# A change to a kernel

A Trainium2 kernel in raw Bass. Each change is traced through the code before it is run; then its result is given, and at the end why.

## The inputs

From the reference program:

~~~python
D_MODEL = 1024
BATCH = 1
SEQ = 256
DEPTH = 2
CTX_LEN = 256
GRID_W = 64
HEAD_DIM = 64
D_MIX = D_MODEL
SSD_WIDTH = 3 * D_MIX // 8
SSD_HEADS = SSD_WIDTH // HEAD_DIM
SSD_GROUPS = 2
SSD_STATE = 64
SSD_CHUNK = 128
HYENA_WIDTH = D_MIX // 4
HYENA_ORDER = 2
HYENA_BANDS = 16
HYENA_POS_DIM = 1 + 2 * HYENA_BANDS
HYENA_FILTER_HIDDEN = 64
MLSTM_WIDTH = D_MIX - SSD_WIDTH - HYENA_WIDTH
MLSTM_HEADS = MLSTM_WIDTH // HEAD_DIM
MLSTM_CHUNK = 128
SHORT_CONV = 3
N_GROUPS = 4
EXPERTS_PER_GROUP = 8
N_EXPERTS = N_GROUPS * EXPERTS_PER_GROUP
TOP_K_IN_GROUP = 2
EXPERT_HIDDEN = 256
N_MOD = 6
EPS = 1e-6
SSD_CONV_CH = SSD_WIDTH + 2 * SSD_GROUPS * SSD_STATE
IN_SIZES = (SSD_WIDTH, SSD_CONV_CH, 2 * SSD_HEADS, (HYENA_ORDER + 1) * HYENA_WIDTH,
            2 * MLSTM_WIDTH, MLSTM_WIDTH, MLSTM_WIDTH, 4 * MLSTM_HEADS)
IN_COLS = sum(IN_SIZES)
kernel_name = 'hybrid_ssd_hyena_mlstm_hmoe_dit'
~~~

The reference program's inputs, by name, type and shape:

~~~text
x: float32 [1, 256, 1024]
c: float32 [1, 1024]
ctx: float32 [1, 256, 1024]
c_ctx: float32 [1024]
w_mod: float32 [2, 1024, 6144]
b_mod: float32 [2, 6144]
norm1_w: float32 [2, 1024]
norm2_w: float32 [2, 1024]
w_in: float32 [2, 1024, 3364]
w_out: float32 [2, 1024, 1024]
ssd_conv_w: float32 [2, 3, 640]
ssd_conv_b: float32 [2, 640]
ssd_dt_bias: float32 [2, 2, 6]
ssd_a_log: float32 [2, 2, 6]
ssd_d: float32 [2, 6]
ssd_norm_w: float32 [2, 384]
hy_conv_w: float32 [2, 3, 768]
hy_conv_b: float32 [2, 768]
hy_pos_w1: float32 [2, 33, 64]
hy_pos_b1: float32 [2, 64]
hy_pos_w2: float32 [2, 64, 64]
hy_pos_b2: float32 [2, 64]
hy_pos_w3: float32 [2, 64, 1024]
hy_freq: float32 [2, 64]
hy_decay: float32 [2, 2, 2, 256]
hy_skip: float32 [2, 2, 256]
ml_conv_w: float32 [2, 3, 768]
ml_conv_b: float32 [2, 768]
ml_gate_b: float32 [2, 2, 2, 6]
ml_norm_w: float32 [2, 384]
grp_router_w: float32 [2, 1024, 4]
grp_router_b: float32 [2, 4]
exp_router_w: float32 [2, 1024, 32]
exp_router_b: float32 [2, 32]
moe_w_gate: float32 [2, 4, 8, 1024, 256]
moe_w_up: float32 [2, 4, 8, 1024, 256]
moe_w_down: float32 [2, 4, 8, 256, 1024]
final_norm_w: float32 [1024]
~~~

## The kernel

This version passes the check below. Parts that the changes do not touch are left out, as marked.

~~~python
from contextlib import ExitStack
import concourse.bass as bass
from concourse import mybir
import numpy as np
F32 = mybir.dt.float32
U32 = mybir.dt.uint32
I32 = mybir.dt.int32
BF16 = mybir.dt.bfloat16
ALU = mybir.AluOpType
ACT = mybir.ActivationFunctionType
AX = mybir.AxisListType
P = 128
D = 1024
KB = D // P
L = 256
DEPTH = 2
NT = 4
GRID_W = 64
ROWS = L // GRID_W
HD = 64
HEADS = 6
MIXW = HEADS * HD
# ... lines 23 to 26 left out
N_GROUPS, PER_GROUP = 4, 8
EXPERTS = N_GROUPS * PER_GROUP
EH = 256
EPS = 1e-6
COL_Z, COL_XBC, COL_DT = 0, MIXW, MIXW + SSD_CH
COL_HY = COL_DT + 2 * HEADS
COL_QK = COL_HY + 3 * HYW
COL_V = COL_QK + 2 * MIXW
COL_O = COL_V + MIXW
COL_G = COL_O + MIXW
NEG = -1.0e30
MAGIC = 12582912.0
# ... lines 39 to 44 stand in the diff
MOST_BLOCKS = -(-NT * P // ITEM_ROWS)
ITEMS = EXPERTS + MORE_ITEMS
EXTRA = (1, 0)
AHEAD = 3
FILTER_ITEMS = (8, 10, 12, 14, 15, 17)
INPROJ_MODS = 9
LAST_MOD_UNIT = 6
MOD_BUFFER = {0: 0, 1: 1, 3: 0, 4: 1, 2: 0, 5: 1}
# ... lines 53 to 56 left out
MIX_ORDER = ((0, 1, 3, 2), (3, 2))
MOD_SLOTS = 6 * D // 256
MOD_FIRST = range(2 * D // 256)
def mods_during(l):
    parts = [(l, n) for n in range(12, 20)]
    parts += [(l + 1, n) for n in MOD_FIRST] if l + 1 < DEPTH else []
    return parts + [(l, n) for n in range(8, 12)] + [(l, n) for n in range(20, 24)]
def mods_of_inproj(l):
    return mods_during(l)[:INPROJ_MODS]
def mods_of_unit(l, u):
    rest = mods_during(l)[INPROJ_MODS:]
    if u > LAST_MOD_UNIT:
        return []
    end = max(0, len(rest) - 2 * (LAST_MOD_UNIT - u))
# ... lines 71 to 76 stand in the diff
    def tick(self, sem, *names, by=1):
        self.count[sem] = self.count.get(sem, 0) + by
        for n in names:
            self.at[n] = (sem, self.count[sem])
        return by
    def due(self, name):
        assert self.first or name in self.at, name
        sem, value = self.at.get(name, ("dve_done", 1000))
        return self.sems[sem], value
def build(nc, A, out, at, first):
    tally = Tally(at, first)
    tick, due = tally.tick, tally.due
    with ExitStack() as ctx:
        def sb(name, cols, dt=F32):
            return ctx.enter_context(nc.sbuf_tensor(name, [P, cols], dt))
        def sem(name):
            tally.sems[name] = ctx.enter_context(nc.semaphore(name))
            return tally.sems[name]
        pe_done, act_done, dve_done = sem("pe_done"), sem("act_done"), sem("dve_done")
        cond_in = sem("cond_in")
        mod_bias_in, nw_in = sem("mod_bias_in"), [sem(f"nw{l}_in") for l in range(DEPTH)]
        dft_in = sem("dft_in")
# ... lines 99 to 105 stand in the diff
        pairs_in = [sem(f"pairs{t}_in") for t in range(NT)]
        pool_done = sem("pool_done")
        gate_bias_in = [[sem(f"gate_bias{l}{n}_in") for n in range(2)] for l in range(DEPTH)]
        more_pe = [sem(f"more_pe{l}") for l in range(DEPTH)]
        more_act = [sem(f"more_act{l}") for l in range(DEPTH)]
        more_dve = [sem(f"more_dve{l}") for l in range(DEPTH)]
        more_rows_in = [sem(f"more_rows{l}_in") for l in range(DEPTH)]
        more_rows_out = [sem(f"more_rows{l}_out") for l in range(DEPTH)]
        more_weights = [sem(f"more_weights{l}_in") for l in range(DEPTH)]
        h2_rows = nc.dram_tensor("h2_rows", (NT * P, D), F32).ap()
        pair_rows = nc.dram_tensor("pair_rows", (MOST_PAIRS, D), F32).ap()
        banks = [ctx.enter_context(nc.psum_tensor(f"bank{b}", [P, 512], F32)) for b in range(BANKS)]
# ... lines 118 to 121 left out
        keep = sb("keep", 4 * P)
        dftc = sb("dftc", 2 * L)
        dfts = sb("dfts", 2 * L)
        dftn = sb("dftn", 2 * 2 * P)
        invc = sb("invc", 2 * L)
        invs = sb("invs", 2 * L)
# ... lines 128 to 148 left out
        hT = sb("hT", KB * 4 * P)
# ... lines 150 to 153 left out
        xbc = sb("xbc", 5 * 512)
        qkT = sb("qkT", 6 * 512)
        hyT = sb("hyT", 6 * 512)
        zotok = sb("zotok", 2 * NT * MIXW)
        ztok, otok = zotok[:, 0:NT * MIXW], zotok[:, NT * MIXW:]
        vaug = sb("vaug", NT * HEADS * 65)
        big = sb("big", 9 * 512)
        hfilt = sb("hfilt", 5 * 512)
        xtok = sb("xtok", NT * 512)
        ktok = sb("ktok", NT * MIXW)
        ysum = sb("ysum", NT * MIXW)
        hsum = sb("hsum", NT * MIXW)
        ring = sb("ring", SLOTS * 2048)
# ... lines 167 to 200 left out
        va_v = vaug[:, :].rearrange("p (t h c) -> p t h c", t=NT, h=HEADS)
# ... lines 202 to 211 left out
        U, SP, CUM, EX, ES, ND, MX, RL, RS = (big_v[:, r, :] for r in range(9))
# ... lines 213 to 224 left out
        fin, squares, attended = hT[:, 1536:1920], hT[:, 1920:2304], hfilt[:, 2048:2560]
# ... lines 226 to 232 left out
        item_hot = hyT[:, 2 * NT * P:2 * NT * (P + 2 * ITEMS)].rearrange("p (n v i) -> p n v i", n=2 * NT, v=2)
        weight_of = ztok[:, 0:48]
        token_of, pair_of = ztok[:, 64:64 + 48].bitcast(U32), ztok[:, 128:128 + 48].bitcast(U32)
        more_expert, more_flag = ztok[:, 192:192 + MORE_ITEMS].bitcast(I32), ztok[:, 208:209].bitcast(I32)
        rows_v = xn_v
        rowsT_v = qkT[:, 0:2 * KB * ITEM_ROWS].rearrange("p (u k n) -> p u k n", u=2, k=KB)
        sg_v = xbc[:, 0:2 * EH].rearrange("p (u n) -> p u n", u=2)
        hid_v = xbc[:, 512:512 + 2 * EH].rearrange("p (u n) -> p u n", u=2)
        hidT_v = xbc[:, 1024:1024 + 4 * ITEM_ROWS].rearrange("p (u f n) -> p u f n", u=2, f=2)
        res_v = hyT[:, 0:2 * D].rearrange("p (u n) -> p u n", u=2)
        two_v = [a.rearrange("p (y d) -> p y d", y=2) for a in (big[:, 0:2048], big[:, 2048:4096],
                                                              hT[:, 0:2048], hT[:, 2048:4096])]
        pair_v = [a.rearrange("p (k n) -> p k n", k=KB) for a in (ring[:, 0:4096], ring[:, 4096:8192], hT[:, :])]
        def first_mod(n):
            if n < 6:
                return pair_v[n // 2][:, :, 256 * (n % 2):256 * (n % 2) + 256]
# ... lines 249 to 254 stand in the diff
            return area.rearrange("p (k n) -> p k n", k=k)
        products = []
        loads = []
        held = {}
        block = ctx.enter_context(nc.Block())
        @block.sync
        def _(sp):
            def weight(name, src, k):
                s = len(loads) % SLOTS
                loads.append(name)
                at[("slot", name)] = s
                if s in held:
                    sp.wait_ge(*due(("used", held[s])))
                held[s] = name
                with nc.allow_non_contiguous_dma(reason="rows of a kilobyte"):
                    sp.dma_start(slot_v(s, k)[:, :, 0:src.shape[-1]], src).then_inc(
                        slot_in[s], tick(f"slot{s}_in", ("load", name), by=16))
            def fetch(group, dst, src):
                with nc.allow_non_contiguous_dma(reason="small parameters"):
                    sp.dma_start(dst, src).then_inc(tally.sems[group], tick(group, (group,), by=16))
            def norm_weights(l):
                fetch(f"nw{l}_in", nw_v[:, 0, :], A["norm1_w"][l].rearrange("(p k) -> p k", k=KB))
                fetch(f"nw{l}_in", nw_v[:, 1, :], A["norm2_w"][l].rearrange("(p k) -> p k", k=KB))
            def parameters(l):
                g = f"params{l}_in"
                if l == 0:
# ... lines 281 to 288 stand in the diff
                for name, n in (("ssd_conv_w", 15), ("ssd_conv_b", 5), ("hy_conv_w", 18), ("hy_conv_b", 6),
                                ("ml_conv_w", 18), ("ml_conv_b", 6), ("ssd_norm_w", 3), ("ml_norm_w", 3),
                                ("hy_skip", 4)):
                    src = A[name][l]
                    src = src.rearrange("w (b c) -> (w b) c", c=P) if len(src.shape) == 2 else \
                        src.rearrange("(b c) -> b c", c=P)
                    fetch(g, prow[r:r + n, :], src)
                    r += n
                for d in range(2):
                    fetch(g, gcolp[32 * d:32 * d + HEADS, 0:1], A["ssd_dt_bias"][l, d].unsqueeze(1))
                    fetch(g, gcolp[64 + 32 * d:64 + 32 * d + HEADS, 0:1], A["ml_gate_b"][l, d, 1].unsqueeze(1))
                    fetch(g, gcolp[64 + 32 * d:64 + 32 * d + HEADS, 1:2], A["ml_gate_b"][l, d, 0].unsqueeze(1))
                    fetch(g, gcolp[32 * d:32 * d + HEADS, 2:3], A["ssd_a_log"][l, d].unsqueeze(1))
                win = A["w_in"][l].rearrange("(p k) n -> p k n", k=KB)
                fetch(g, wgr_v[:, :, 0:12], win[:, :, COL_DT:COL_DT + 12])
                fetch(g, wgr_v[:, :, 12:36], win[:, :, COL_G:COL_G + 24])
                fetch(g, rw_v[:, :, 0:4], A["grp_router_w"][l].rearrange("(p k) n -> p k n", k=KB))
                fetch(g, rw_v[:, :, 4:36], A["exp_router_w"][l].rearrange("(p k) n -> p k n", k=KB))
# ... lines 307 to 314 stand in the diff
                    fetch(h, hcol[0:FH, c:c + 1], A[name][l].unsqueeze(1))
# ... lines 316 to 321 stand in the diff
            def modulation(l, n):
                wm = A["w_mod"][l].rearrange("(p k) n -> p k n", k=KB)
                weight(("mod", l, n), wm[:, :, 256 * n:256 * n + 256], KB)
            def first_pair(n):
                wm, s = A["w_mod"][0].rearrange("(p k) n -> p k n", k=KB), (0, 2, 4)[n]
                with nc.allow_non_contiguous_dma(reason="rows of two kilobytes"):
                    sp.dma_start(pair_v[n], wm[:, :, 512 * n:512 * n + 512]).then_inc(
                        slot_in[s], tick(f"slot{s}_in", ("load", ("mod", 0, 2 * n)), ("load", ("mod", 0, 2 * n + 1)), by=16))
                if s < SLOTS:
                    held[s] = held[s + 1] = ("mod", 0, 2 * n + 1)
            def first_single(n):
                wm = A["w_mod"][0].rearrange("(p k) n -> p k n", k=KB)
                with nc.allow_non_contiguous_dma(reason="rows of a kilobyte"):
                    sp.dma_start(first_mod(n), wm[:, :, 256 * n:256 * n + 256]).then_inc(
                        slot_in[n], tick(f"slot{n}_in", ("load", ("mod", 0, n)), by=16))
            for l in range(DEPTH):
                t0 = 0 if l == 0 else 2
                if l == 0:
# ... lines 340 to 346 stand in the diff
                        fetch("x_in", x_v[row::ROWS, 2:4, :],
                              A["x"][0, row * GRID_W:(row + 1) * GRID_W, :].rearrange("(t w) d -> w t d", t=2))
                    first_pair(1)
                    first_pair(2)
                    for name, t in (("dftc", dftc), ("dfts", dfts), ("dftn", dftn)):
                        fetch("dft_in", t[:, :], A["const_" + name])
                    first_single(6)
                    for layer in range(DEPTH):
                        fetch("mod_bias_in", bmod_v[:, layer], A["b_mod"][layer].rearrange("(m p k) -> p m k", m=6, k=KB))
                    norm_weights(0)
                    first_single(7)
                win = A["w_in"][l].rearrange("(p k) n -> p k n", k=KB)
                early = mods_of_inproj(l)
                for name, c0, n in (("hy", COL_HY, 768), ("qk", COL_QK, 768), ("xbc", COL_XBC, 640),
                                    ("v", COL_V, 384), ("z", COL_Z, 384), ("o", COL_O, 384)):
                    for q in range((n + 255) // 256):
                        w = min(256, n - 256 * q)
                        weight((name, l, q), win[:, :, c0 + 256 * q:c0 + 256 * q + w], KB)
                        if (l, name, q) == (0, "hy", 0):
                            parameters(0)
                        if (l, name, q) == (0, "hy", 1):
                            for const, t in (("gsel", gsel), ("mask", ysum[:, 1024:1024 + 2 * P]), ("keep", keep),
                                             ("iom", iom), ("invc", invc), ("invs", invs)):
# ... lines 370 to 375 stand in the diff
                for q in range(4):
                    weight(("wout", l, q), wo[:, :, 256 * q:256 * q + 256], KB)
# ... lines 378 to 413 stand in the diff
                for who in ("pe", "act", "dve"):
                    sp.wait_ge(*due(("end", who, l, "moe")))
                with sp.If(flag != 0):
                    with sp.Fori(0, MORE_ITEMS - EXTRA[l]) as i:
# ... lines 418 to 426 stand in the diff
                        sp.wait_ge(*due(("pairs written", l)))
                    sp.dma_start(two_v[t - t0], pair_rows.rearrange("(y t p) d -> t p y d", y=2, p=P)[t]).then_inc(
                        pairs_in[t], tick(f"pairs{t}_in", ("pairs", l, t), by=16))
            for t in range(2):
                sp.wait_ge(*due(("result", t)))
                for row in range(ROWS):
                    c0 = row * GRID_W + t * P // ROWS
                    sp.dma_start(out[0, c0:c0 + P // ROWS, :], xn_v[row::ROWS, t, :]).then_inc(out_written, 16)
            sp.wait_ge(out_written, 2 * ROWS * 16)
        @block.tensor
        def _(pe):
            def product(name):
                n = len(products)
                products.append(name)
                at[("bank", name)] = n % BANKS
# ... lines 442 to 449 left out
            def mm(o, a, b, s=True, e=True, **k):
                return nc.tensor.matmul(o, a, b, start=s, stop=e, **k)
            def slot(name, k):
                return slot_v(at[("slot", name)], k)
            def stage_end(l, stage):
                pe.drain().then_inc(pe_done, tick("pe_done", ("end", "pe", l, stage)))
                pe.wait_ge(*due(("end", "act", l, stage)))
                pe.wait_ge(*due(("end", "dve", l, stage)))
            def modulation(l, n):
                b = product(("mod", l, n))
                pe.wait_ge(*due(("load", ("mod", l, n))))
# ... lines 461 to 464 left out
                last.then_inc(pe_done, made(("mod", l, n), ("used", ("mod", l, n))))
# ... lines 466 to 472 left out
            def filter_step(l, n, parts=range(5)):
                if n == 0:
                    b = product(("hid1", l))
                    pe.wait_ge(*due((f"hidden{l}_in",)))
                    mm(b[0:FH, 0:L], w1[0:POS, :], feats[0:POS, :]).then_inc(pe_done, made(("hid1", l)))
                elif n == 1:
                    b = product(("hid2", l))
                    pe.wait_ge(*due(("sin", l, 0)))
                    mm(b[0:FH, 0:L], w2[0:FH, :], hid_c[0:FH, :]).then_inc(pe_done, made(("hid2", l)))
                elif n == 2:
                    pe.wait_ge(*due((f"taps{l}_in",)))
                    for t in range(2):
                        for e in range(2):
                            b = product(("taps", l, t, e))
                            pe.wait_ge(*due(("sin", l, 1)))
                            mm(b[:, :], hid_c[0:FH, t * P:(t + 1) * P], w3[0:FH, 512 * e:512 * e + 512]).then_inc(pe_done, made(("taps", l, t, e)))
                elif n == 3:
# ... lines 490 to 493 left out
                    last.then_inc(pe_done, made(("tap rows", l)))
                elif n == 4:
                    b = product(("tapsum", l))
                    pe.wait_ge(*due(("tap rows in", l)))
# ... lines 498 to 514 left out
            for l in range(DEPTH):
# ... lines 516 to 538 left out
                def small_columns():
                    b = product(("pcol", l))
                    pe.wait_ge(*due((f"params{l}_in",)))
# ... lines 542 to 544 left out
                for k in range(KB):
                    for s in range(2):
                        b = product(("h1", l, k, s))
                        pe.wait_ge(*due(("xn", l, 1)))
# ... lines 549 to 567 left out
                def gate_sums():
                    b = product(("gate sums", l))
                    pe.wait_ge(*due((f"params{l}_in",)))
# ... lines 571 to 574 left out
                def gates():
                    for y in range(2):
                        b = product(("gates", l, y))
                        pe.wait_ge(*due(("gate sums in", l)))
                        mm(b[:, :], gsel_v[:, y, :], t2).then_inc(pe_done, made(("gates", l, y)))
                def channel_major(name, blocks, q, lo):
                    pe.wait_ge(*due(("load", (name, l, q))))
                    w = slot((name, l, q), KB)
                    for i in range(min(2, blocks - 2 * q)):
# ... lines 584 to 589 left out
                        used = [("used", (name, l, q))] if blk == min(2 * q + 1, blocks - 1) else []
                        last.then_inc(pe_done, made((name, l, blk), *used))
# ... lines 592 to 594 left out
                def token_major(name, tiles):
                    pe.wait_ge(*due(("load", (name, l, 0))))
                    pe.wait_ge(*due(("load", (name, l, 1))))
                    for t in tiles:
# ... lines 599 to 604 left out
                        used = [("used", (name, l, q)) for q in range(2)] if t == NT - 1 else []
                        last.then_inc(pe_done, made((name, l, t), *used))
# ... lines 607 to 624 left out
                def hyena_back(o):
                    if l == 0:
                        pe.wait_ge(*due(("consts_in",)))
                    for c in range(2):
# ... lines 629 to 635 left out
                        last.then_inc(pe_done, made(("yt", l, o, c)))
                def tokens(c):
                    b = product(("xtok", l, c))
                    pe.wait_ge(*due(("xbc done", l)))
# ... lines 640 to 642 left out
                    last.then_inc(pe_done, made(("xtok", l, c)))
# ... lines 644 to 649 left out
                def scan_columns(c):
                    b = product(("cols", l, c))
                    pe.wait_ge(*due(("rows", l)))
# ... lines 653 to 655 left out
                def decay_columns():
                    b = product(("dcb", l))
                    pe.wait_ge(*due(("diag", l)))
                    mm(b[:, :], ones[:, :], MX).then_inc(pe_done, made(("dcb", l)))
# ... lines 660 to 692 left out
                def weights_of(u):
# ... lines 694 to 706 left out
                    for g in range(2):
                        b = product(("cb", l, u, g))
                        mm(b[:, 0:P], xbc_v[64 * g:64 * g + 64, 3, ck], xbc_v[64 * g:64 * g + 64, 4, ck]).then_inc(pe_done, made(("cb", l, u, g)))
# ... lines 710 to 715 left out
                def mixed(t):
# ... lines 717 to 723 left out
                    pe.wait_ge(*due(("ml out", l, t)))
# ... lines 725 to 728 left out
                def outputs_of(u):
                    i, d, c = units[u]
                    ck = slice(c * P, (c + 1) * P)
                    if c >= t0:
# ... lines 733 to 743 left out
                        last.then_inc(pe_done, made(("mn", l, u)))
                        if i > 0:
                            b = product(("yi", l, u))
                            pe.wait_ge(*due(("state", l, u - 2)))
                            mm(b[:, 0:384], xbc_v[:, 4, ck], sst_v[:, d, :]).then_inc(pe_done, made(("yi", l, u)))
# ... lines 749 to 751 left out
                            last.then_inc(pe_done, made(("mi", l, u)))
# ... lines 753 to 801 left out
                def out_quarter(t, half, q, b):
                    pe.wait_ge(*due(("load", ("wout", l, 2 * half + q))))
# ... lines 804 to 811 left out
                    if q:
                        used = [("used", ("wout", l, q)) for q in range(4)] if (t, half) == (order[-1], 1) else []
                        last.then_inc(pe_done, made(("out", l, t, half), *used))
                def normed_columns(t):
                    for half in range(2):
                        b = product(("h2", l, t, half))
                        pe.wait_ge(*due(("xn", l, 2, t)))
                        for k in range(4):
                            last = nc.tensor.transpose(b[:, k * P:(k + 1) * P], xn_v[:, t, 4 * half + k::KB], ident[:, :])
                        last.then_inc(pe_done, made(("h2", l, t, half)))
                def router(t):
# ... lines 823 to 827 left out
                    last.then_inc(pe_done, made(("router", l, t)))
                    for half in range(2):
# ... lines 830 to 833 left out
                        last.then_inc(pe_done, made(("h2 rows", l, t, half)))
# ... lines 835 to 863 left out
                pe.wait_ge(*due((f"route{l}_in",)))
                if l == 0:
                    pe.wait_ge(*due(("chosen", l, 0)))
# ... lines 867 to 870 left out
                pe.wait_ge(*due(("chosen", l, 2)))
                for t in range(2, NT):
                    last = rank_of(ranks, t)
                last.then_inc(pe_done, made(("rank", l)))
                b = product(("tables", l))
                combos = [y * NT + t for y in range(2) for t in range(t0, NT)]
                for n in combos:
                    pe.wait_ge(*due(("one-hot", l)))
                    last = mm(b[:, 0:2 * ITEMS], slot_hot[:, n, :], item_hot[:, n, :, :], n == combos[0], n == combos[-1])
                last.then_inc(pe_done, made(("tables", l)))
                stage_end(l, "router")
                R, items_now = ITEM_ROWS, EXPERTS + EXTRA[l]
                def gathered(j):
                    b = product(("gathered", l, j))
                    pe.wait_ge(*due(("rows", l, j)))
                    for k in range(KB):
                        last = nc.tensor.transpose(b[:, k * R:(k + 1) * R], rows_v[0:R, j % 4, k * P:(k + 1) * P],
                                                   ident[0:R, 0:R])
                    last.then_inc(pe_done, made(("gathered", l, j)))
                def gate_up(j):
                    keys = [("expert", l, 3 * j + y) for y in range(2)]
                    b = product(("gate up", l, j))
                    pe.wait_ge(*due(("rowsT", l, j)))
                    for key in keys:
# ... lines 895 to 908 stand in the diff
                    key = ("expert", l, 3 * j + 2)
# ... lines 910 to 920 stand in the diff
                    gate_up(j)
                    if j == 4:
                        gate_rows(1)
                    if j == 5:
                        pe.wait_ge(*due(("more table", l)))
                        flag = pe.value_load(more_flag[0:1, :], min_val=0, max_val=MORE_ITEMS)
                    if l + 1 < DEPTH and j in FILTER_ITEMS[:5]:
                        filter_step(l + 1, FILTER_ITEMS.index(j))
                    if l + 1 < DEPTH and 0 <= j - FILTER_ITEMS[5] < 5:
# ... lines 930 to 934 left out
                    hidden(j)
                down(items_now - 1)
                stage_end(l, "moe")
                with pe.If(flag != 0):
                    pe.nop().then_inc(more_pe[l], 1)
                    with pe.Fori(0, MORE_ITEMS - EXTRA[l]) as i:
                        pe.wait_ge(more_rows_in[l], i * 16 + 16)
                        for k in range(KB):
                            last = nc.tensor.transpose(banks[k // 4][:, k % 4 * P:(k % 4 + 1) * P],
                                                       rows_v[:, 3, k * P:(k + 1) * P], ident[:, :])
                        last.then_inc(more_pe[l], 1)
                        pe.wait_ge(more_dve[l], i * MORE_DVE + 2)
                        pe.wait_ge(more_weights[l], i * 48 + 48)
                        for k in range(KB):
                            for y in range(2):
                                last = mm(banks[2][R * y:R * y + R, 0:EH], rowsT_v[:, 0, k, :], slot_v(y, KB)[:, k, :],
                                          k == 0, k == KB - 1)
# ... lines 952 to 958 stand in the diff
                        for f in range(2):
                            for half in range(2):
                                last = mm(banks[4][R * half:R * half + R, :], hidT_v[:, 0, f, :],
                                          slot_v(2, 2)[:, f, 512 * half:512 * half + 512], f == 0, f == 1)
                        last.then_inc(more_pe[l], 1)
                    pe.wait_ge(more_dve[l], (MORE_ITEMS - EXTRA[l]) * MORE_DVE)
        def consumer(who, eng, sem_name):
            done = tally.sems[sem_name]
            def step(ins, *names):
                ins.then_inc(done, tick(sem_name, ("own", who), *names))
                eng.wait_ge(*due(("own", who)))
            def bank(name):
                return banks[at[("bank", name)]]
            def stage_end(l, stage):
                eng.drain().then_inc(done, tick(sem_name, ("end", who, l, stage)))
                for other in ("pe", "act", "dve"):
                    if other != who:
                        eng.wait_ge(*due(("end", other, l, stage)))
            return step, bank, stage_end
        @block.gpsimd
        def _(pool):
# ... lines 980 to 985 left out
            for l in range(DEPTH):
                t0 = 0 if l == 0 else 2
                for n in range(2):
                    m = 3 * n + 2
                    pool.wait_ge(*due(("modrow", l, 4 * m + 3)))
                    pool.dma_start(modrow(m)[2:3, :], A["b_mod"][l:l + 1, m * D:(m + 1) * D]).then_inc(
                        gate_bias_in[l][n], tick(f"gate_bias{l}{n}_in", ("gate bias", l, n), by=16))
                for t in MIX_ORDER[l]:
                    pool.wait_ge(*due(("h2 staged", l, t)))
                    pool.dma_start(h2_rows[t * P:(t + 1) * P, :], xn_v[:, t, :]).then_inc(
                        rows_out[t % 2], tick(f"rows{t % 2}_out", ("h2 written", l, t % 2), by=16))
                pool.wait_ge(*due(("h2 written", l, 0)))
                pool.wait_ge(*due(("h2 written", l, 1)))
                pool.wait_ge(*due(("item tables", l)))
                R, items_now = ITEM_ROWS, EXPERTS + EXTRA[l]
                def rows(j):
                    gather(rows_v[0:R, j % 4, :], token_of[0:R, j:j + 1]).then_inc(
# ... lines 1003 to 1005 left out
                for j in range(items_now):
# ... lines 1007 to 1010 left out
                    if j == 0:
                        pool.wait_ge(*due(("pair table", l)))
                    if j == 5:
                        pool.wait_ge(*due(("more table", l)))
# ... lines 1015 to 1017 left out
                    scatter(res_v[0:R, j % 2, :], pair_of[0:R, j:j + 1]).then_inc(
                        rows_out[j % 2], tick(f"rows{j % 2}_out", ("scattered", l, j), by=16))
                for u in range(2):
                    pool.wait_ge(rows_out[u], tally.count[f"rows{u}_out"])
                for u in range(4):
                    pool.wait_ge(rows_in[u], tally.count[f"rows{u}_in"])
                for who in ("pe", "act", "dve"):
                    pool.wait_ge(*due(("end", who, l, "moe")))
                with pool.If(flag != 0):
                    with pool.Fori(0, MORE_ITEMS - EXTRA[l]) as i:
# ... lines 1028 to 1030 left out
                        gather(rows_v[0:R, 3, :], index[0:R, 0:1]).then_inc(more_rows_in[l], 16)
# ... lines 1032 to 1034 left out
                        scatter(res_v[0:R, 0, :], index[0:R, 1:2]).then_inc(more_rows_out[l], 16)
                        pool.wait_ge(more_rows_out[l], i * 16 + 16)
                pool.drain().then_inc(pool_done, tick("pool_done", ("pairs written", l)))
        @block.scalar
        def _(act):
# ... lines 1040 to 1068 left out
            for l in range(DEPTH):
# ... lines 1070 to 1133 left out
                for blk in range(5):
                    a0 = n0 if blk == 4 else 0
                    act.wait_ge(*due(("conv", "xbc", l, blk)))
# ... lines 1137 to 1150 left out
                def tokens(c):
                    act.wait_ge(*due(("made", ("xtok", l, c))))
# ... lines 1153 to 1193 left out
                def segments(u):
# ... lines 1195 to 1197 left out
                    for m in range(2):
                        for j in range(2):
                            act.wait_ge(*due(("made", ("w", l, u, m, j))))
                            b = bank(("w", l, u, m, j))
                            if u >= 2 and units[u - 2][2] >= t0:
                                act.wait_ge(*due(("made", ("mn", l, u - 2))))
# ... lines 1204 to 1208 left out
                def gated_squares(t):
                    act.wait_ge(*due(("gated", l, t)))
# ... lines 1211 to 1282 left out
                for t in order:
                    act.wait_ge(*due(("x attended", l, t)))
# ... lines 1285 to 1288 left out
                    act.wait_ge(*due(("made", ("h2", l, t, 0))))
# ... lines 1290 to 1294 left out
                    for half in range(2):
                        act.wait_ge(*due(("made", ("h2 rows", l, t, half))))
# ... lines 1297 to 1303 left out
                R, items_now = ITEM_ROWS, EXPERTS + EXTRA[l]
# ... lines 1305 to 1310 left out
                for j in range(items_now):
# ... lines 1312 to 1315 left out
                    if j == 5:
                        gate_rows(1)
                        act.wait_ge(*due(("more table", l)))
# ... lines 1319 to 1325 left out
                with act.If(flag != 0):
                    with act.Fori(0, MORE_ITEMS - EXTRA[l]) as i:
                        act.wait_ge(more_pe[l], i * MORE_PRODUCTS + 3)
                        nc.scalar.activation(sg_v[0:R, 0, :], banks[2][0:R, 0:EH], ACT.Silu).then_inc(more_act[l], 1)
            t0 = 2
            for t in range(2, NT):
                act.wait_ge(*due(("x updated", DEPTH - 1, t)))
# ... lines 1333 to 1336 left out
        def _(dve):
# ... lines 1338 to 1371 left out
            def filter_step(l, n, parts=range(5)):
                if n < 2:
                    two_pi = 2 * np.pi
                    c1 = 6.28125
# ... lines 1376 to 1386 left out
                    if n:
                        dve.wait_ge(*due((f"taps{l}_in",)))
                        stt(decays, decays, -1.0, decays, MUL, MAX, ("decay", l))
                elif n == 2:
                    for t in range(2):
                        for e in range(2):
                            dve.wait_ge(*due(("window", l, t)))
                            dve.wait_ge(*due(("made", ("taps", l, t, e))))
# ... lines 1395 to 1398 left out
                elif n == 3:
                    dve.wait_ge(*due(("made", ("tap rows", l))))
# ... lines 1401 to 1413 left out
            for l in range(DEPTH):
                t0 = 0 if l == 0 else 2
                n0 = t0 * P
                streams = range(0 if l == 0 else 1, 2)
                def modulators(n):
                    stt(ab_v[:, 2 * n, :, :], modc_v[:, l, 3 * n + 1, :, :], 1.0,
                        nw_v[:, n, :].unsqueeze(2).broadcast_to([P, KB, 2]), ADD, MUL)
                    copy(ab_v[:, 2 * n + 1, :, :], modc_v[:, l, 3 * n, :, :], ("ab", l, n))
                def small_columns():
                    dve.wait_ge(*due((f"params{l}_in",)))
                    dve.wait_ge(*due(("made", ("pcol", l))))
# ... lines 1425 to 1430 stand in the diff
                    filter_step(l, 0)
                    step(V.memset(vaug[:, :], 1.0))
                    filter_step(l, 1)
                    step(V.memset(sst[:, :], 0.0))
                    step(V.memset(cst[:, :], 0.0))
                    filter_step(l, 2)
                def rms(n, src, cols_, width, tiles, name=None):
                    ts(small[:, 4:8], small[:, 0:4], 1.0 / width, EPS, MUL, ADD)
# ... lines 1439 to 1453 left out
                dve.wait_ge(*due((f"nw{l}_in",)))
# ... lines 1455 to 1506 left out
                def gated_filter(o):
                    for c in range(2):
                        dve.wait_ge(*due(("made", ("yt", l, o, c))))
# ... lines 1510 to 1609 left out
                dve.wait_ge(*due(("rows", l)))
# ... lines 1611 to 1654 left out
                def combine(u):
                    i, d, c = units[u]
                    if c >= t0:
# ... lines 1658 to 1665 left out
                        if i > 0:
# ... lines 1667 to 1672 left out
                            dve.wait_ge(*due(("made", ("mi", l, u))))
# ... lines 1674 to 1676 left out
                            dve.wait_ge(*due(("made", ("mn", l, u))))
                            b = bank(("mn", l, u))
                            tt(nds, b[:, 0:390], nds, ADD, ("read", ("mn", l, u)))
                        else:
                            dve.wait_ge(*due(("made", ("mn", l, u))))
# ... lines 1682 to 1722 left out
                def gated(t):
# ... lines 1724 to 1791 left out
                R = ysum[:, 0:144].rearrange("p (t n) -> p t n", t=NT)
# ... lines 1793 to 1799 left out
                def normed_columns(t):
                    dve.wait_ge(*due(("made", ("h2", l, t, 1))))
# ... lines 1802 to 1806 left out
                def logits(t):
                    dve.wait_ge(*due(("made", ("router", l, t))))
# ... lines 1809 to 1835 left out
                for n, t in enumerate(order):
                    for half in range(2):
                        cs_ = slice(512 * half, 512 * half + 512)
                        dve.wait_ge(*due(("made", ("out", l, t, half))))
# ... lines 1840 to 1860 left out
                dve.wait_ge(*due((f"route{l}_in",)))
                rank, blk, item = (room(nt * 32).rearrange("p (t n) -> p t n", t=nt) for _ in range(3))
                both = room(2 * nt * 32).rearrange("p (y t n) -> p y t n", y=2, t=nt)
                more, upto, first_of, base = room(32), room(32), room(32), room(32)
# ... lines 1865 to 1869 left out
                dve.wait_ge(*due(("made", ("rank", l))))
# ... lines 1871 to 1945 left out
                for j in range(items_now):
                    if j >= 2:
                        dve.wait_ge(*due(("made", ("hidden", l, j - 2))))
# ... lines 1949 to 1971 left out
                with dve.If(flag != 0):
                    with dve.Fori(0, MORE_ITEMS - EXTRA[l]) as i:
# ... lines 1974 to 1978 left out
                        V.tensor_tensor(hid_v[0:R2, 0, :], sg_v[0:R2, 0, :], banks[2][R2:2 * R2, 0:EH], MUL).then_inc(more_dve[l], 1)
                        dve.wait_ge(more_pe[l], i * MORE_PRODUCTS + 4)
                        V.tensor_copy(hidT_v[:, 0, :, :], banks[3][:, 0:2 * P].rearrange("p (f n) -> p f n", f=2)[:, :, 0:R2]).then_inc(more_dve[l], 1)
# ... lines 1982 to 1987 left out
                    dve.wait_ge(more_dve[l], (MORE_ITEMS - EXTRA[l]) * MORE_DVE)
# ... lines 1989 to 1996 left out
def constants():
# ... lines 1998 to 2001 left out
    keep = np.ones((P, 4, P), f4)
# ... lines 2003 to 2010 left out
    dftn = np.stack([tp(cn[:, :P]), tp(sn[:, :P])], 1)
# ... lines 2012 to 2030 left out
    c = dict(ident=np.eye(P), gsel=gsel, mask=mask, keep=keep, dftc=tp(cos), dfts=tp(sin), dftn=dftn,
             invc=tp(ic), invs=tp(is_), feats=feats, tcol=tcol,
# ... lines 2033 to 2041 left out
def kernel(**inputs):
# ... lines 2043 to 2046 left out
    at = {}
    for first in (True, False):
# ... lines 2049 to 2055 left out
~~~

## The check

Each version is built for the chip and then run in the instruction-level simulator with its race detector on. The run must end, and the outputs must be finite and agree with the reference within bounds. A version can fail by a data race, a semaphore race, a deadlock, NaN or inf, wrong values, a read of memory that it has not written, or a refusal by the build. The simulator fills memory that was never written with NaN and refuses most reads of bytes that still belong to an earlier tile.

## Change 1, to the kernel above

~~~diff
--- before.py
+++ after.py
@@ -39,6 +39,9 @@
 BANKS = 8
 SLOTS = 4
 MOE_SLOTS = 8
+ONCE = (8, 9, 10, 11, 12, 13)
+FIRST_SLOTS = ((8, 9, 6, 7, 0, 1, 2, 3, 10, 4, 5), (11, 12, 8, 9, 6, 13, 7, 0, 1, 2, 3, 10, 4, 5))
+NEXT_SLOTS = (6, 7, 0, 1, 2, 3, 4, 5)
 MOST_PAIRS = 2 * NT * P
 ITEM_ROWS = 64
 MORE_ITEMS = (MOST_PAIRS - EXPERTS) // ITEM_ROWS
@@ -71,6 +74,9 @@
     return rest[max(0, end - 2) if u else 0:end]
 def vectors_after(parts):
     return [(l, n // 4) for l, n in parts if n % 4 == 3 and n // 4 not in (2, 5)]
+def expert_slot(l, n):
+    first = FIRST_SLOTS[l]
+    return first[n] if n < len(first) else NEXT_SLOTS[(n - len(first)) % MOE_SLOTS]
 class Tally:
     def __init__(self, at, first):
         self.at, self.first, self.count, self.sems = at, first, {}, {}
@@ -99,7 +105,7 @@
         hidden_in, taps_in = ([sem(f"{n}{l}_in") for l in range(DEPTH)] for n in ("hidden", "taps"))
         consts_in, x_in, norm_in, out_written = sem("consts_in"), sem("x_in"), sem("norm_in"), sem("out_written")
         params_in = [sem(f"params{l}_in") for l in range(DEPTH)]
-        slot_in = [sem(f"slot{s}_in") for s in range(MOE_SLOTS)]
+        slot_in = [sem(f"slot{s}_in") for s in range(MOE_SLOTS + len(ONCE))]
         route_in = [sem(f"route{l}_in") for l in range(DEPTH)]
         rows_in = [sem(f"rows{b}_in") for b in range(4)]
         rows_out = [sem(f"rows{b}_out") for b in range(2)]
@@ -249,6 +255,16 @@
             return slot_v(n, KB)
         def mix_stats(t):
             return small[:, 12 + 7 * t:19 + 7 * t]
+        pieces = [(ring[:, s * 2048:(s + 1) * 2048],) for s in range(SLOTS)] + [
+            (hT[:, 0:2048],), (hT[:, 2048:4096],), (xtok[:, 0:2048],), (zotok[:, 1024:3072],),
+            (qkT[:, 1024:3072],), (xbc[:, 1536:2560], vaug[:, 0:1024]), (hsum[:, 0:1024], hyT[:, 2048:3072]),
+            (x[:, 0:2048],), (dftc[:, :], dfts[:, :], dftn[:, :], invc[:, :]),
+            (hfilt[:, 1024:2048], invs[:, :], keep[:, :])]
+        def columns_of(s, c0, n):
+            for piece in pieces[s]:
+                if c0 < piece.shape[-1]:
+                    return piece[:, c0:c0 + n]
+                c0 -= piece.shape[-1]
         def slot_v(s, k):
             area = (ring[:, s * 2048:(s + 1) * 2048] if s < SLOTS else
                     (hT[:, 0:2048], hT[:, 2048:4096], xtok[:, 0:2048], zotok[:, 1024:3072])[s - SLOTS])
@@ -281,8 +297,8 @@
                     sp.wait_ge(*due(("gcolp zero",)))
                     sp.wait_ge(*due(("wgr zero",)))
                 else:
-                    for who in ("pe", "act", "dve"):
-                        sp.wait_ge(*due(("end", who, l - 1, "router")))
+                    sp.wait_ge(*due(("made", ("rank", l - 1))))
+                    sp.wait_ge(*due(("chosen", l - 1, 2)))
                 if l:
                     norm_weights(l)
                 r = 0
@@ -307,8 +323,8 @@
                 fetch(g, rb[:, 0:4], A["grp_router_b"][l].partition_broadcast(P))
                 fetch(g, rb[:, 4:36], A["exp_router_b"][l].partition_broadcast(P))
                 fetch(g, ssdd[:, :], A["ssd_d"][l].partition_broadcast(P))
-            def filter_parameters(l):
-                h, g = f"hidden{l}_in", f"taps{l}_in"
+            def hidden_parameters(l):
+                h = f"hidden{l}_in"
                 fetch(h, w1[0:POS, :], A["hy_pos_w1"][l])
                 fetch(h, w2[0:FH, :], A["hy_pos_w2"][l])
                 for c, name in enumerate(("hy_pos_b1", "hy_pos_b2", "hy_freq")):
@@ -316,6 +332,8 @@
                 if l == 0:
                     fetch(h, feats[0:POS, :], A["const_feats"])
                     fetch(h, tcol[:, :], A["const_tcol"])
+            def tap_parameters(l):
+                g = f"taps{l}_in"
                 fetch(g, w3[0:FH, :], A["hy_pos_w3"][l])
                 fetch(g, decays,
                       A["hy_decay"][l].rearrange("e o c -> (e o c)").partition_broadcast(P))
@@ -340,7 +358,8 @@
                     fetch("cond_in", cond_v[:, :, 0], A["c"][0].rearrange("(p k) -> p k", k=KB))
                     fetch("cond_in", cond_v[:, :, 1], A["c_ctx"].rearrange("(p k) -> p k", k=KB))
                     fetch("cond_in", ident[:, :], A["const_ident"])
-                    filter_parameters(0)
+                    hidden_parameters(0)
+                    tap_parameters(0)
                     first_pair(0)
                     fetch("x_in", x_v[:, 0:2, :], A["ctx"][0].rearrange("(t p) d -> p t d", p=P))
                     for row in range(ROWS):
@@ -370,6 +389,28 @@
                                 fetch("consts_in", t[:, :], A["const_" + const])
                         if early:
                             modulation(*early.pop(0))
+                wgt, wup = (A[name][l].rearrange("g e (p k) f -> (g e) p (k f)", k=KB) for name in ("moe_w_gate", "moe_w_up"))
+                wdn = A["moe_w_down"][l].rearrange("g e (p f) d -> (g e) p (f d)", f=2)
+                matrices = 3 * (EXPERTS + EXTRA[l])
+                def expert(n):
+                    name, s, w = ("expert", l, n), expert_slot(l, n), (wgt, wup, wdn)[n % 3]
+                    at[("slot", name)] = s
+                    src = w[n // 3] if n < 3 * EXPERTS else w[bass.ds(extra, 1)].rearrange("e p n -> (e p) n")
+                    if s < MOE_SLOTS:
+                        held[s] = name
+                    c0 = 0
+                    for piece in pieces[s]:
+                        c1 = c0 + piece.shape[-1]
+                        sp.dma_start(piece, src[:, c0:c1]).then_inc(
+                            slot_in[s], tick(f"slot{s}_in", *([("load", name)] if c1 == 2048 else []), by=16))
+                        c0 = c1
+                started = 0
+                if l:
+                    sp.wait_ge(*due(("xn", l, 1)))
+                    expert(0)
+                    sp.wait_ge(*due(("made", ("yt", l, 1, 1))))
+                    expert(1)
+                    started = 2
                 for part in mods_during(l)[INPROJ_MODS:]:
                     modulation(*part)
                 wo = A["w_out"][l].rearrange("(k p) n -> p k n", p=P)
@@ -378,36 +419,35 @@
                 sp.wait_ge(*due(("hy z", l, 2)))
                 for name, dst in (("tri", tri), ("iota", iota), ("items", items), ("pair_no", pair_no)):
                     fetch(f"route{l}_in", dst, A["const_" + name])
-                wgt = A["moe_w_gate"][l].rearrange("g e (p k) f -> (g e) p k f", k=KB)
-                wup = A["moe_w_up"][l].rearrange("g e (p k) f -> (g e) p k f", k=KB)
-                wdn = A["moe_w_down"][l].rearrange("g e (f p) d -> (g e) p f d", p=P)
-                for j in range(EXPERTS + EXTRA[l]):
-                    if l + 1 < DEPTH and j == 3:
+                for n in range(started, len(FIRST_SLOTS[l])):
+                    s = expert_slot(l, n)
+                    if s in (8, 9, 13):
+                        sp.wait_ge(*due(("made", ("mn", l, 2 * NT - 1))))
+                        sp.wait_ge(*due(("made", ("mi", l, 2 * NT - 1))))
+                    elif s == 6:
+                        sp.wait_ge(*due(("gated", l, MIX_ORDER[l][-1])))
+                    elif s == 7:
+                        sp.wait_ge(*due(("ml out", l, MIX_ORDER[l][-1])))
+                    elif s < SLOTS:
+                        sp.wait_ge(*due(("used", held[s])))
+                    elif s == 10:
+                        sp.wait_ge(*due(("x attended", l, MIX_ORDER[l][-1])))
+                    else:
+                        sp.wait_ge(*due(("made", ("h2 rows", l, MIX_ORDER[l][-1], 1))))
+                    expert(n)
+                if l + 1 < DEPTH:
+                    parameters(l + 1)
+                    hidden_parameters(l + 1)
+                for n in range(len(FIRST_SLOTS[l]), matrices):
+                    sp.wait_ge(*due(("used", held[expert_slot(l, n)])))
+                    if n == len(FIRST_SLOTS[l]):
                         sp.wait_ge(*due(("more table", l)))
-                        filter_parameters(l + 1)
-                    if l + 1 < DEPTH and j == 26:
-                        parameters(l + 1)
-                    if j == 5:
-                        sp.wait_ge(*due(("more table", l)))
+                        if l + 1 < DEPTH:
+                            tap_parameters(l + 1)
                         flag = sp.value_load(more_flag[0:1, :], min_val=0, max_val=MORE_ITEMS)
-                    for y, w in enumerate((wgt, wup, wdn)):
-                        name, s = ("expert", l, 3 * j + y), (6, 7, 0, 1, 2, 3, 4, 5)[(3 * j + y) % MOE_SLOTS]
-                        at[("slot", name)] = s
-                        if 3 * j + y == 0:
-                            sp.wait_ge(*due(("gated", l, MIX_ORDER[l][-1])))
-                        if 3 * j + y == 1:
-                            sp.wait_ge(*due(("ml out", l, MIX_ORDER[l][-1])))
-                        if 3 * j + y == 6:
-                            sp.wait_ge(*due(("made", ("h2 rows", l, MIX_ORDER[l][-1], 1))))
-                        if 2 <= 3 * j + y < 6 or 3 * j + y >= MOE_SLOTS:
-                            sp.wait_ge(*due(("used", held[s])))
-                        held[s] = name
-                        if j == EXPERTS and y == 0:
-                            extra = sp.value_load(more_expert[0:1, 0:1], min_val=0, max_val=EXPERTS - 1)
-                        src = w[j] if j < EXPERTS else w[bass.ds(extra, 1)].rearrange("e p k f -> (e p) k f")
-                        with nc.allow_non_contiguous_dma(reason="rows of a kilobyte"):
-                            sp.dma_start(slot_v(s, KB if y < 2 else 2), src).then_inc(
-                                slot_in[s], tick(f"slot{s}_in", ("load", name), by=16))
+                    if n == 3 * EXPERTS:
+                        extra = sp.value_load(more_expert[0:1, 0:1], min_val=0, max_val=EXPERTS - 1)
+                    expert(n)
                 if l + 1 == DEPTH:
                     sp.wait_ge(*due(("more table", l)))
                     fetch("norm_in", final_w, A["final_norm_w"].partition_broadcast(P))
@@ -418,9 +458,9 @@
                         e = sp.value_load(more_expert[0:1, bass.ds(i + EXTRA[l], 1)], min_val=0, max_val=EXPERTS - 1)
                         sp.wait_ge(more_pe[l], i * MORE_PRODUCTS + 1)
                         with nc.allow_non_contiguous_dma(reason="rows of a kilobyte"):
-                            sp.dma_start(slot_v(0, KB), wgt[bass.ds(e, 1)].rearrange("e p k f -> (e p) k f")).then_inc(more_weights[l], 16)
-                            sp.dma_start(slot_v(1, KB), wup[bass.ds(e, 1)].rearrange("e p k f -> (e p) k f")).then_inc(more_weights[l], 16)
-                            sp.dma_start(slot_v(2, 2), wdn[bass.ds(e, 1)].rearrange("e p k f -> (e p) k f")).then_inc(more_weights[l], 16)
+                            sp.dma_start(pieces[0][0], wgt[bass.ds(e, 1)].rearrange("e p n -> (e p) n")).then_inc(more_weights[l], 16)
+                            sp.dma_start(pieces[1][0], wup[bass.ds(e, 1)].rearrange("e p n -> (e p) n")).then_inc(more_weights[l], 16)
+                            sp.dma_start(pieces[2][0], wdn[bass.ds(e, 1)].rearrange("e p n -> (e p) n")).then_inc(more_weights[l], 16)
                     sp.wait_ge(more_pe[l], (MORE_ITEMS - EXTRA[l]) * MORE_PRODUCTS + 1)
                 for t in range(t0, NT):
                     if t == t0:
@@ -895,14 +935,14 @@
                         pe.wait_ge(*due(("load", key)))
                     for k in range(KB):
                         for y in range(2):
-                            last = mm(b[R * y:R * y + R, 0:EH], rowsT_v[:, j % 2, k, :], slot(keys[y], KB)[:, k, :],
+                            last = mm(b[R * y:R * y + R, 0:EH], rowsT_v[:, j % 2, k, :], columns_of(at[("slot", keys[y])], 256 * k, 256),
                                       k == 0, k == KB - 1)
                     last.then_inc(pe_done, made(("gate up", l, j), *[("used", key) for key in keys]))
                 def hidden(j):
                     b = product(("hidden", l, j))
                     pe.wait_ge(*due(("hid", l, j)))
                     for f in range(2):
-                        last = nc.tensor.transpose(b[:, f * R:(f + 1) * R], hid_v[0:R, j % 2, f * P:(f + 1) * P],
+                        last = nc.tensor.transpose(b[:, f * R:(f + 1) * R], hid_v[0:R, j % 2, f::2],
                                                    ident[0:R, 0:R])
                     last.then_inc(pe_done, made(("hidden", l, j)))
                 def down(j):
@@ -910,11 +950,11 @@
                     b = product(("down", l, j))
                     pe.wait_ge(*due(("load", key)))
                     pe.wait_ge(*due(("hidT", l, j)))
-                    w = slot(key, 2)
+                    s = at[("slot", key)]
                     for f in range(2):
                         for half in range(2):
                             last = mm(b[R * half:R * half + R, :], hidT_v[:, j % 2, f, :],
-                                      w[:, f, 512 * half:512 * half + 512], f == 0, f == 1)
+                                      columns_of(s, 1024 * f + 512 * half, 512), f == 0, f == 1)
                     last.then_inc(pe_done, made(("down", l, j), ("used", key)))
                 gathered(0)
                 for j in range(items_now):
@@ -952,7 +992,7 @@
                         last.then_inc(more_pe[l], 1)
                         pe.wait_ge(more_dve[l], i * MORE_DVE + 3)
                         for f in range(2):
-                            last = nc.tensor.transpose(banks[3][:, f * P:(f + 1) * P], hid_v[:, 0, f * P:(f + 1) * P],
+                            last = nc.tensor.transpose(banks[3][:, f * P:(f + 1) * P], hid_v[:, 0, f::2],
                                                        ident[:, :])
                         last.then_inc(more_pe[l], 1)
                         pe.wait_ge(more_dve[l], i * MORE_DVE + 4)
@@ -1425,6 +1465,7 @@
                     b = bank(("pcol", l))
                     copy(pcol[:, 0:78], b[:, 0:78], ("read", ("pcol", l)))
                 if l:
+                    step(V.memset(va_v[:, :, :, HD:HD + 1], 1.0))
                     small_columns()
                     residual(l - 1)
                 else:
~~~

### Trace

1. The hunks, in order.
 - `ONCE`, `FIRST_SLOTS`, `NEXT_SLOTS` and `expert_slot` give 14 slots, with 11 first places in layer 0 and 14 in layer 1.
 - `slot_in` grows by six semaphores.
 - `pieces` and `columns_of` map slots 8 to 13 onto qkT, xbc+vaug, hsum+hyT, x, dftc/dfts/dftn/invc, and hfilt/invs/keep.
 - `parameters(l)` swaps three router stage ends for `("made", ("rank", l-1))` and `("chosen", l-1, 2)`.
 - Filter parameters split into hidden and tap parts.
 - `expert(n)` replaces the weight loop. Two loads start early in layer 1, and the others follow the new waits.
 - The `more` loop uses 2-D sources.
 - PE reads `columns_of` and transposes `hid_v[..., f::2]`.
 - DVE adds a memset of vaug's ones columns in layer 1.

2. Piece widths. Do they total 2048, and does `c1 == 2048` fire once? Slot 9 is 1024+1024 and slot 10 is 1024+1024. Slot 12 is `2*L` = 512 four times, with dftn `2*2*P` = 512. Slot 13 is 1024+512+512. x gives 2048 directly. Each multi-piece load ticks 16 per DMA and the name takes the last count: 32, 32, 64 and 64 on a slot's first use. PE therefore waits for the full sum of all pieces, as the DMA rule about shared semaphores requires. Slot 9 in layer 1 ends at 64 and slot 8 at 32, after PE consumed the layer 0 values.

3. Does a read straddle a piece? Gate and up read 256 columns at `256*k`, and every boundary is a multiple of 512. Down reads 512 columns at 0, 512, 1024 and 1536. In layer 0, n=8 (down of item 2) is in slot 10, split at 1024. In layer 1, n=5 is down in slot 13, split at 1024 and 1536, and n=11 is in slot 10. All reads fall inside one piece.

4. Hidden-unit order. The source is `"g e (p f) d -> (g e) p (f d)"`, so partition p, block f holds row 2p+f at columns 1024f. The transpose of `hid_v[0:R, j % 2, f::2]` puts hidden unit 2p+f on partition p: 128 columns, step 2, within one partition row. The sums match. In the `more` loop `slot_v(2, 2)[:, f, ...]` reads the same layout and its transpose was changed too. Gate and up keep (p k), flattened as k f, with f 256 wide, which equals the read at `256*k`.

5. Slot recycling. Layer 0 has matrices = 99 and len = 11. n=11 goes to slot 6, held by n=2; n=12 to slot 7, held by n=3; n=13 to slot 0, held by n=4. n=17 and n=18 go to slots 4 and 5, held by 9 and 10. A middle trip, n=50: (50-11)%8=7, slot 5, held by n=42. The last, n=98: 87%8=7, slot 5, held by n=90. Layer 1: n=14 to slot 6, held by n=4, and n=95: 81%8=1, slot 7, held by n=87. The once-only slots never enter `held`, and `NEXT_SLOTS` never asks for them. Every reuse waits on `("used", ...)`, incremented by the reading matmul.

6. `extra` is bound at n=96, just before `expert(96)`, and serves 97 and 98; layer 1 stops at 95. The `more table` wait at n=11 comes before it. The table lies at ztok 192 to 209, below slot 7's start of 1024.

7. Do live MoE buffers overlap the new slots? MORE_ITEMS = (1024-32)//64 = 15, so ITEMS = 47. rowsT ends at qkT 1024, where slot 8 starts. hidT ends at xbc 1280, below 1536. item_hot ends at hyT 8*(128+94) = 1776, res_v at 2048, and slot 10 starts at 2048. `attended` starts at hfilt 2048, where slot 13 ends. The router's R is in ysum. No printed view crosses.

8. Slots 8, 9 and 13 wait on `("mn", l, 7)` and `("mi", l, 7)`. Are these names made in layer 1, where outputs need `c >= t0` = 2? The units list is left out. `MIX_ORDER` ends in tile 2 in both layers, which fits unit 7 being the reverse direction's chunk 2 rather than chunk 0; i>0 gives `mi`. The Trainium skill's tensor-engine page states that MATMULs complete in program order, so earlier reads of qkT, xbc and vaug by PE are complete. Late ACT or DVE reads of them are not printed.

9. What does layer 1 need that layer 0 now destroys? qkT, xbc, hyT and hsum carry layer activations. vaug 0:1024 held ones columns, set only by the layer 0 memset. The added `V.memset(va_v[:, :, :, HD:HD + 1], 1.0)` covers all NT*HEADS ones columns, after the moe stage end that waited for PE's reads. The value copies touch columns 0 to 63, which are disjoint. x, the DFT tables, invs and keep are overwritten only in layer 1, the last one.

10. Layer 1 early loads. Slot 11 writes x tiles 0 and 1 after `("xn", l, 1)`, the name PE needs before transposing all of h1. Output tiles have t0 = 2, so x 0:2048 has no printed later reader. Slot 12 waits for `("yt", l, 1, 1)`, the inverse transform of the last order and c, so all forward and inverse tables were read.

11. Can that wait stall SP? Remaining modulations are issued after it. Layer 1 has 16 parts, nine in the projection, seven left. `mods_of_unit` gives end = 7-2*(6-u): zero for units 0, 1 and 2, and one at unit 3. PE stalls only if `hyena_back(1)` comes after unit 3's modulation. The calling order is left out, but nothing printed closes a cycle. Projection weights are all issued earlier.

12. Parameters(1) now arrive early in layer 0's MoE. rw is read by router matmuls before `rank` on the in-order PE, rb by DVE's logits before `chosen 2`, and nw's second half by modulators before h2. The memory of prow and gcolp is left out, so an alias with routing tables cannot be judged. Hidden parameters move ahead of `more table`, while w3 and decays stay behind it. The first filter step at j=8 waits on `hidden1_in`, and the second-hand tap wait follows later. `tap_parameters(1)` is issued at n=11, far before its use.

13. Stall check at SP's n=11. It needs used(expert 2), the down of item 0, whose three loads are n=0 to 2, already issued. Then `more table`, which DVE makes from routing, independent of loads from n=11 on. PE's own wait is at j=5. No cycle.

14. Slot 10 waits for `("x attended", l, last)`: every out product was read, so mixed transposes of hsum and the hyena gates were consumed. The DVE scratch `room(...)` has its base in a left-out line. Should it sit in hsum, a race would follow, but no printed line shows this. Operands are legal: fp32 SBUF into matmuls, and 2-D DMAs with contiguous last dimension.

15. Weighing: every printed layout, count and reuse closes. The riskiest new access is slot 9's write over vaug and xbc, closed by the `mn`/`mi` waits and by the added memset. Residual risk lies in unprinted aliases (prow, room) and PE's calling order. The forecast is a pass.

Verdict before the run: it passes the check (chance of passing: 75 in 100).

### Result

The version passed the check.

## Why change 1 passed

A near version failed with a data race:

~~~text
RaceCondition: Single-core race (core 0)
WRITE(qkT) without proper synchronization with prior op READ(qkT) which is PE instruction #1222, but this WRITE is only synchronized with PE instructions through #1218. The current op is SDMA packets on HWDGE queue of SP (qSPDynamicHW) engines 0,1,2,3,4,5,6,7,8,9,10,11,12,13,14,15 (#106 on engine 0).
Prior Instruction I-2481 :  PE Matmult out=[dt.float32@bank2_set+260:[[512, 128], [1, 130]]] in=[dt.float32@cst_set+650:[[780, 128], [1, 130]], dt.float32@qkT_set+1280:[[3072, 128], [1, 128]]] start_tensor_calc=True stop_tensor_calc=True tile_size=(128, 128) tile_position=(0, 0)  update:S[pe_done]++1
[cut]
~~~

From that version to this one:

~~~diff
--- before.py
+++ after.py
@@ -424,4 +424,5 @@
                     if s in (8, 9, 13):
                         sp.wait_ge(*due(("made", ("mn", l, 2 * NT - 1))))
+                        sp.wait_ge(*due(("made", ("mi", l, 2 * NT - 1))))
                     elif s == 6:
                         sp.wait_ge(*due(("gated", l, MIX_ORDER[l][-1])))
~~~

Slot 8 is `qkT[:, 1024:3072]`, and SP loads an expert matrix there while the same stage still uses qkT as mLSTM operands. For slots 8, 9 and 13, `expert(n)` is preceded by waits on `("mn", l, 2 * NT - 1)` and `("mi", l, 2 * NT - 1)`. In `outputs_of`, `mn` is incremented first; where `i > 0`, `yi` and then `mi` follow. `mn` alone therefore does not cover the last readers.

The near version lacked only the `mi` wait. Its message reports a PE read of qkT from element 1280, 128 columns, which is block 2, tokens 256 to 383, inside slot 8. That Matmult is PE #1222, writes 130 columns from column 260 with `cst` as its other operand, and increments `pe_done`. The DMA was ordered only through #1218. The likely pair is `mn` of unit 7 at #1218 and the last `mi` matmul of that unit at #1222; the message gives no product names.

The deciding rule comes from the message: a write needs synchronization with the prior read. The tensor-engine page adds that MATMULs complete in program order, so the wait on the last `mi` increment also covers the printed `yi` read of `xbc_v[:, 4, ck]`, which lies in slot 9. The added memset restores the ones columns of vaug. A run on a chip: not run.

The trace in hindsight. The forecast was right. Steps 8 and 15 decided it, naming both waits and PE's in-order completion, but neither showed that `mn` alone falls short, although the printed order of `mn`, `yi`, `mi` shows it.

Step 2 is false in "32, 32, 64 and 64": slot 13 has three pieces, so its count is 48. Waiting on the last tick still covers all three.

Steps 8, 11, 12 and 14 rested on left-out lines: the units list, late ACT or DVE readers, the calling order, the memory of prow and gcolp, and the base of `room`. The pass settles these for the simulator. The message's chunk at tokens 256 to 383 agrees with step 8's guess that unit 7 is chunk 2.

To carry over. When a DMA prefetch reuses an operand buffer of a running stage, find the last matmul in issue order that reads those columns and check that the wait covers it, directly or through another engine that waited for it, and not only an earlier product of the same unit.
